# A change to a kernel

A Trainium2 kernel in Tile. Each change is traced through the code before it is run; then its result is given, and at the end why.

## The inputs

From the reference program:

~~~python
D_MODEL = 1024
BATCH = 1
SEQ = 256
DEPTH = 2
GRID_W = 64
CTX_LEN = 256
EPS = 1e-6
ROPE_THETA = 10000.0
Q_BLOCK = 128
LRU_WIDTH = 512
LRU_BLOCKS = 8
LRU_BLOCK = LRU_WIDTH // LRU_BLOCKS
CONV_W = 4
LRU_C = 8.0
MLA_HEADS = 8
MLA_Q_RANK = 256
MLA_KV_RANK = 128
MLA_NOPE = 64
MLA_ROPE = 32
MLA_V = 64
MLA_SCALE = (MLA_NOPE + MLA_ROPE) ** -0.5
GQA_HEADS = 8
GQA_KV_HEADS = 2
GQA_GROUP = GQA_HEADS // GQA_KV_HEADS
GQA_DIM = 64
GQA_SCALE = GQA_DIM ** -0.5
N_BRANCH = 3
BRANCH_W = 512
N_GROUPS = 4
EXPERTS_PER_GROUP = 8
N_EXPERTS = N_GROUPS * EXPERTS_PER_GROUP
TOP_K = 2
D_EXPERT = 256
KV_SIZES = (LRU_WIDTH, MLA_KV_RANK, MLA_ROPE, GQA_KV_HEADS * GQA_DIM, GQA_KV_HEADS * GQA_DIM)
Q_SIZES = (LRU_WIDTH, MLA_Q_RANK, GQA_HEADS * GQA_DIM, N_BRANCH * D_MODEL)
KV_SIDE = LRU_WIDTH + MLA_KV_RANK + MLA_ROPE + 2 * GQA_KV_HEADS * GQA_DIM
D_IN = KV_SIDE + LRU_WIDTH + MLA_Q_RANK + GQA_HEADS * GQA_DIM + N_BRANCH * D_MODEL
~~~

The reference program's inputs, by name, type and shape:

~~~text
x: float32 [1, 256, 1024]
c: float32 [1, 1024]
ctx: float32 [1, 256, 1024]
c_ctx: float32 [1024]
w_mod: float32 [2, 1024, 6144]
b_mod: float32 [2, 6144]
g_mix: float32 [2, 1024]
g_ffn: float32 [2, 1024]
w_in: float32 [2, 1024, 5280]
conv_w: float32 [2, 4, 512]
conv_b: float32 [2, 512]
lru_wa: float32 [2, 2, 8, 64, 64]
lru_ba: float32 [2, 2, 512]
lru_wi: float32 [2, 2, 8, 64, 64]
lru_bi: float32 [2, 2, 512]
lru_lambda: float32 [2, 2, 512]
mla_gq: float32 [2, 256]
mla_wuq: float32 [2, 256, 768]
mla_gkv: float32 [2, 128]
mla_wukv: float32 [2, 128, 1024]
gqa_gq: float32 [2, 64]
gqa_gk: float32 [2, 64]
w_branch: float32 [2, 3, 512, 1024]
w_out: float32 [2, 1024, 1024]
moe_wg: float32 [2, 1024, 4]
moe_bg: float32 [2, 4]
moe_we: float32 [2, 1024, 32]
moe_be: float32 [2, 32]
moe_w1: float32 [2, 32, 1024, 256]
moe_w3: float32 [2, 32, 1024, 256]
moe_w2: float32 [2, 32, 256, 1024]
g_final: float32 [1024]
~~~

## The kernel

This version passes the check below. Parts that the changes do not touch are left out, as marked.

~~~python
import math
import numpy as np
import concourse.bass as bass
import concourse.tile as tile
from concourse import mybir
F32 = mybir.dt.float32
F32R = mybir.dt.float32r
BF16 = mybir.dt.bfloat16
I32 = mybir.dt.int32
AF = mybir.ActivationFunctionType
ALU = mybir.AluOpType
AX = mybir.AxisListType.X
PSUM = bass.MemoryType.PSUM
D, SEQ, CTX, DEPTH = 1024, 256, 256, 2
EPS = 1e-6
CAP = 64
NE = 32
W_BLOCKS = [(0, 256), (256, 256), (512, 160), (672, 256), (928, 256), (1184, 256),
            (1440, 256), (1696, 256), (1952, 256)] + [(2208 + 256 * i, 256) for i in range(12)]
W_OFF = {}
_o = 0
for _c, _n in W_BLOCKS:
    W_OFF[_c] = (_o, _n)
    _o += 8 * _n
CI, CPM, CPG, CON, COH, CTR, CRT, CIO, CSL = 0, 128, 256, 384, 416, 448, 576, 1600, 1856
NC = 1872 + 32
SGM, SGF, SCW, SCB, SBA, SBI, SLM, SGQ, SGKV, SHQ, SHK, SBM, SBR, SWR = (
    0, 8, 16, 32, 36, 44, 52, 60, 62, 63, 64, 65, 113, 114)
NS = 114 + 8 * 36
class Net:
    def __init__(self, tc, ap, dbg=None):
        self.tc, self.nc, self.ap, self.dbg = tc, tc.nc, ap, dbg or {}
        self.fallback, self.nw, self.na = True, 3, (19, 20)
        self.wcnt = self.nx = 0
        self.nb1 = 16
    def ps(self, tag, shape=(128, 512), dt=F32, name=None):
        return self.pp.tile(list(shape), dt, tag=tag, name=name or "ps_" + tag)
    def tiny(self, shape, dt=F32, name="ty"):
        return self.ty.tile(list(shape), dt, name=name)
    def tiny1(self, shape, dt=F32, name="ty"):
        return self.ty1.tile(list(shape), dt, name=name)
    def dump(self, name, ap):
        if name in self.dbg:
            self.nc.sync.dma_start(self.dbg[name], ap)
    def mark(self, name, ins):
        if hasattr(self, "marks"):
            self.marks.append((name, ins.ins.name))
    def dumpi(self, name, i, ap):
        if name in self.dbg:
            self.nc.sync.dma_start(self.dbg[name][:, i, :], ap)
    def wblock(self, src, shape):
        n = self.wcnt % (self.nw + self.nx)
        self.wcnt += 1
        if n < self.nw:
            t = self.wp.tile([128, 2048], F32, tag="w", name="wblk")
        else:
            t = self.mo.tile([128, 2048], F32, tag="wx", name="wblk", bufs=self.nx)
        n = int(np.prod(shape))
        v = t[:, :n]
        if len(shape) == 2:
            v = v.rearrange("p (a b) -> p a b", b=shape[1])
        elif len(shape) == 3:
            v = v.rearrange("p (a b c) -> p a b c", b=shape[1], c=shape[2])
        if src is not None:
            self.nc.sync.dma_start(v, src)
        return v
    def win(self, l, c):
        off, n = W_OFF[c]
        return self.wblock(self.ap["w_in"][l, :, off:off + 8 * n].rearrange("p (k c) -> p k c", c=n), (8, n))
    def rsqrt(self, out, ms, shape):
        v = self.nc.vector
        y, t = out, self.tiny(shape, name="nt")
        v.tensor_scalar(y.bitcast(I32), ms.bitcast(I32), -0.5, 1597463007.0, op0=ALU.mult, op1=ALU.add)
        for _ in range(3):
            v.tensor_tensor(t, y, y, op=ALU.mult)
            v.scalar_tensor_tensor(t, t, -0.5, ms, op0=ALU.mult, op1=ALU.mult)
            v.scalar_tensor_tensor(y, t, 1.5, y, op0=ALU.add, op1=ALU.mult)
    def bcast_rows(self, ps, cols):
        for t, c in enumerate(cols):
            self.nc.tensor.transpose(ps[:, 128 * t:128 * t + 128], c, self.ident)
    def stat(self, p, j, off, T):
        sq = self.sqp.tile([128, 512], F32, tag="sq", name="sq")
        self.nc.scalar.activation(sq[:, :T], self.xT[:, j, off:off + T], AF.Square)
        q = j % 4
        self.nc.tensor.matmul(p[32 * q:32 * q + 32, :T], self.ones32, sq[:, :T], start=j < 4, stop=j >= 4)
    def rows(self):
        return self.sqp.tile([128, 512], F32, tag="rows", name="rows")
    def rstd(self, p, T, rows=None):
        nc, TT = self.nc, T // 128
        if rows is None:
            rows = self.rows()
            nc.vector.tensor_copy(rows[:, :T], p[:, :T])
        pc = self.ps("t", (128, 4, 128))
        for t in range(TT):
            nc.tensor.transpose(pc[:, t, :], rows[:, 128 * t:128 * t + 128], self.ident)
        ss = self.tiny([128, TT], name="ss")
        nc.vector.reduce_sum(ss, pc[:, :TT, :].rearrange("p t (c r) -> p t c r", r=32)[:, :, :, 0], axis=AX)
        ms = self.tiny([128, TT], name="ms")
        nc.vector.tensor_scalar(ms, ss, 1.0 / D, EPS, op0=ALU.mult, op1=ALU.add)
        r = self.tiny([128, TT], name="rs")
        self.rsqrt(r, ms, [128, TT])
        return r
    def rstd_b(self, r, T):
        pb = self.ps("m")
        self.bcast_rows(pb, [r[:, t:t + 1].to_broadcast([128, 128]) for t in range(T // 128)])
        return pb
    def norm(self, pb, off, T, G, SH, j, out):
        nc = self.nc
        for s in range(T // 256):
            r = 1 - s if T == 512 else 0
            c = slice(256 * s, 256 * s + 256)
            nc.vector.scalar_tensor_tensor(out[:, c], self.xT[:, j, off:off + T][:, c], G[:, j, r:r + 1], pb[:, c],
                                           op0=ALU.mult, op1=ALU.mult)
            nc.scalar.activation(out[:, c], out[:, c], AF.Identity, bias=SH[:, j, r:r + 1])
    def norm_split(self, pb, G, SH, j, hi, lo):
        nc = self.nc
        t = self.sqp.tile([128, 512], F32, tag="sq", name="hf")
        for s in range(2):
            c, sh = slice(256 * s, 256 * s + 256), SH[:, j, 1 - s:2 - s]
            nc.vector.scalar_tensor_tensor(t[:, c], self.xT[:, j, c], G[:, j, 1 - s:2 - s], pb[:, c],
                                           op0=ALU.mult, op1=ALU.mult)
            if j % 2:
                nc.scalar.activation(hi[:, c], t[:, c], AF.Identity, bias=sh)
                nc.vector.scalar_tensor_tensor(lo[:, c], t[:, c], sh, hi[:, c].bitcast(F32),
                                               op0=ALU.add, op1=ALU.subtract)
            else:
                nc.scalar.activation(t[:, c], t[:, c], AF.Identity, bias=sh)
        if j % 2 == 0:
            self.split(t, hi, lo, nc.gpsimd)
    def split(self, src, hi, lo, eng=None):
        self.nc.scalar.activation(hi, src, AF.Copy)
        if eng is None:
            self.nc.vector.tensor_tensor(lo, src, hi.bitcast(F32), op=ALU.subtract)
        else:
            self.gtt(lo, src, hi.bitcast(F32), ALU.subtract)
    def gtt(self, out, a, b, op):
        self.nc.gpsimd.tensor_tensor(out, a, b, op=op)
    def gcopy(self, out, a):
        self.nc.gpsimd.tensor_scalar(out, a, 1.0, None, op0=ALU.mult)
    def wsplit(self, w, c0, nk, m=128, eng=None):
        parts = []
        for k0 in range(0, nk, 4):
            t = self.mx.tile([128, 2, 4, 128], F32R, tag="sp", name="spl")
            hi, lo = t[:, 0, :, :m], t[:, 1, :, :m]
            self.split(w[:, k0:k0 + 4, c0:c0 + m], hi, lo, eng)
            parts += [(hi[:, k], lo[:, k]) for k in range(4)]
        return parts
    def dense(self, p, w, x, cs, first=True, last=True, mark=None):
        nk = len(x)
        for k in range(nk):
            (hi, lo), (xh, xl) = w[k], x[k]
            i = self.nc.tensor.matmul(p, hi, xh[:, cs], start=first and k == 0, stop=False)
            if k == 0 and mark:
                self.mark(mark, i)
            self.nc.tensor.matmul(p, hi, xl[:, cs], start=False, stop=False)
            self.nc.tensor.matmul(p, lo, xh[:, cs], start=False, stop=last and k == nk - 1)
    def gr(self, tag, name, dt=F32, shape=(128, 512)):
        return self.mx.tile(list(shape), dt, tag=tag, name=name)
    def gl(self, tag, name, dt=F32):
        return self.mx.tile([128, self.Tq], dt, tag="b" if tag == "a" and self.Tq == 256 else tag, name=name)
    def mod_steps(self, l, b):
        st = {}
        def step(k):
            if k == 0:
                st["p"] = self.ps("d")
            p = st["p"]
            w = self.wblock(self.ap["w_mod"][l, 128 * k:128 * k + 128, 2048 * b:2048 * b + 2048], (2048,))
            for c in range(4):
                self.nc.tensor.matmul(p[32 * c:32 * c + 32, :], self.csil[:, k, :], w[:, 512 * c:512 * c + 512],
                                      start=k == 0, stop=k == 7)
            if k == 7:
                self.mod_end(l, b, p)
        return [lambda k=k: step(k) for k in range(8)]
    def mod_first(self, l):
        nc, st = self.nc, {}
        def step(h, k2):
# ... lines 177 to 180 left out
            if place == "w":
                w = self.wblock(None, (2, 2, 512))
            elif place == "t":
                w = self.gr("lt", "wm", F32, (128, 4, 512)).rearrange("p (a b) c -> p a b c", b=2)
            else:
                w = None
            c0 = 512 * h
            if w is None:
                ws = [[self.gr("z", "wm") for _ in range(2)] for _ in range(2)]
                for i in range(2):
# ... lines 191 to 204 left out
            if k2 < 3:
                return
            v = nc.vector
            m = self.sqp.tile([128, 512], F32, tag="rows", name="mrow")
            v.tensor_copy(m[:, :256], p[:, :256])
            pt = self.ps("t", (128, 4, 128))
            for j in range(2):
                nc.tensor.transpose(pt[:, j, :], m[:, 128 * j:128 * j + 128], self.ident)
            M, sm = self.modT[l], self.small[l]
            dst = M[:, 0:16, :].rearrange("p (s h c j) r -> p h s c j r", h=2, c=2, j=2)[:, h]
            src = pt[:, 0:2].rearrange("p j (s c q) -> p s c j q", s=2, c=2)
            bm = sm[:, SBM:SBM + 16].rearrange("p (s h c j) -> p h s c j", h=2, c=2, j=2)[:, h]
            for i in range(2):
# ... lines 218 to 221 left out
    def mod_end(self, l, b, p):
        nc = self.nc
        m = self.sqp.tile([128, 512], F32, tag="rows", name="mrow")
        nc.vector.tensor_copy(m, p)
        pt = self.ps("t", (128, 4, 128))
        for j in range(4):
            nc.tensor.transpose(pt[:, j, :], m[:, 128 * j:128 * j + 128], self.ident)
        bm = self.small[l][:, SBM + 16 * b:SBM + 16 * b + 16].rearrange("p (c j) -> p c j", j=4)
        src = pt.rearrange("p j (c q) -> p c j q", q=32)
        dst = self.modT[l][:, 16 * b:16 * b + 16, :].rearrange("p (c j) r -> p c j r", j=4)
        for r in range(2):
            nc.vector.tensor_tensor(dst[:, :, :, r], src[:, :, :, r], bm, op=ALU.add)
        M, sm = self.modT[l], self.small[l]
        if b == 0:
            self.gain(M[:, 8:16, :], sm[:, SGM:SGM + 8])
        elif b == 1:
            nc.vector.tensor_scalar(M[:, 16:24, :], M[:, 16:24, :], 0.5, None, op0=ALU.mult)
        else:
            self.gain(M[:, 32:40, :], sm[:, SGF:SGF + 8])
            self.router_cols(l)
    def router_cols(self, l):
        nc, v = self.nc, self.nc.vector
        M, sm = self.modT[l], self.small[l]
        wr = sm[:, SWR:SWR + 288].rearrange("p (k c) -> p k c", c=36)
        for r in range(2 if l == 0 else 1):
            v.tensor_tensor(self.wrg[l][:, r], wr, M[:, 32:40, r:r + 1].to_broadcast([128, 8, 36]), op=ALU.mult)
        p = self.ps("t")
        for k in range(8):
# ... lines 250 to 253 left out
        for r in range(2):
            nc.tensor.transpose(p[:, r, :36], bc[:36, r:r + 1].to_broadcast([36, 128]), self.ident[:36, :36])
        v.tensor_copy(self.rrow[l], p[:, :, :36])
    def gain(self, sc, g):
        for r in range(2):
            self.nc.vector.scalar_tensor_tensor(sc[:, :, r], sc[:, :, r], 1.0, g, op0=ALU.add, op1=ALU.mult)
    def proj(self, tag, w, c0, m, cs, hT, mark=None, xs=None):
        p = self.ps(tag)
        self.dense(p[:m, cs], self.wsplit(w, c0, 8, m), hT, xs or cs, mark=mark)
        return p
    def mixer(self, l, pb):
        nc, tc = self.nc, self.tc
        v, s, g = nc.vector, nc.scalar, nc.gpsimd
        sm, M = self.small[l], self.modT[l]
        full = l == 0
        lo, Tq = (0, 512) if full else (256, 256)
        self.Tq = Tq
        L, A, Z = slice(lo, 512), slice(0, 512), slice(0, Tq)
# ... lines 272 to 282 left out
        def xsplit(kh, i):
            return self.wsplit(w[i // 2][:, 4 * kh:4 * kh + 4], 128 * (i % 2), 4)
        xw = [xsplit(0, i) for i in range(3)]
        hT = []
        for j in range(8):
            hi, lw = self.gr("h", "hTh", F32R), self.gr("h", "hTl", F32R)
            self.norm_split(pb, M[:, 8:16, :], M[:, 0:8, :], j, hi, lw)
            hT.append((hi, lw))
        mods = self.mod_steps(0, 1) + self.mod_steps(0, 2) if full else self.mod_steps(1, 2)
        def domods(n):
            for _ in range(min(n, len(mods))):
                mods.pop(0)()
        bd = []
        for i in range(4):
            t = self.mx.tile([128, 4, 128], F32, tag="z" if full else "a", name="bd")
# ... lines 298 to 319 left out
        wuq = self.mx.tile([128, 2, 768], F32, tag="wuq", name="wuq")
        nc.sync.dma_start(wuq, ap["mla_wuq"][l].rearrange("(k p) c -> p k c", p=128))
        wukv = self.mx.tile([128, 1024], F32, tag="wukv", name="wukv")
# ... lines 323 to 325 left out
        def lru(i2):
            A_, G_ = {}, {}
            T = self.gr("lt", "lt", F32, (128, 4, 512))
# ... lines 329 to 362 left out
        def sq_of(p, cs):
            q = self.sqp.tile([128, 512], F32, tag="sq", name="sqn")
            s.activation(q[:, cs], p[:, cs], AF.Square)
            return q
        def tok_major(rows, parts):
            pc = self.ps("t", (128, 4, 128))
            for t in range(4):
                n = parts(t)
                if n:
                    nc.tensor.transpose(pc[:, t, :n], rows[:n, 128 * t:128 * t + 128], self.ident[:n, :n])
            return pc
        def rope_in(x, n, perm, cs, sn, eng):
            pr = self.ps("m")
            nc.tensor.matmul(pr[:n, :256], perm[:n, :n], x[:n], start=True, stop=True)
            a = self.sqp.tile([128, 512], F32, tag="sq", name="ra")
            v.tensor_tensor(a[:n, :256], pr[:n, :256], sn[:n], op=ALU.mult)
            if eng is v:
                v.tensor_tensor(x[:n], x[:n], cs[:n], op=ALU.mult)
            else:
                self.gtt(x[:n], x[:n], cs[:n], ALU.mult)
            v.tensor_tensor(x[:n], x[:n], a[:n, :256], op=ALU.add)
# ... lines 384 to 390 left out
        rows = self.sqp.tile([128, 512], F32, tag="rows", name="rows")
# ... lines 392 to 408 left out
        ms = self.tiny([128, 4, 2], name="mms")
# ... lines 410 to 414 left out
        pb = self.ps("m")
        self.bcast_rows(pb, [mrs[:, t, 0:1].to_broadcast([128, 128]) for t in range(4)])
        v.tensor_tensor(ckv, ckv, pb, op=ALU.mult)
        self.dump(f"ckv{l}", ckv)
        domods(0 if full else 2)
        gel = []
        def gates(i2):
            w = self.win(l, 928 + 256 * i2)
            for i in (2 * i2, 2 * i2 + 1):
                p = self.proj("acc", w, 128 * (i % 2), 128, L, hT)
                a, x = self.gl("z", "ga"), self.gl("gt", "gx")
                s.activation(x, p[:, L], AF.Copy)
                s.activation(a, p[:, L], AF.Square, scale=0.044715 ** 0.5)
                v.scalar_tensor_tensor(a, a, 1.0, x, op0=ALU.add, op1=ALU.mult)
                s.activation(a, a, AF.Tanh, scale=0.7978845608028654)
                v.scalar_tensor_tensor(a, a, 1.0, x, op0=ALU.add, op1=ALU.mult)
                gel.append(a)
# ... lines 432 to 447 left out
        def merge(b, j, y):
# ... lines 449 to 462 left out
            v.scalar_tensor_tensor(gt, gt, 1.0, pp[:, L], op0=ALU.add, op1=ALU.mult)
            self.gtt(zT[j], zT[j], gt, ALU.add)
            if b == 2:
                hi, lw = self.gl("a", "zh", F32R), self.gl("a", "zl", F32R)
                self.split(zT[j], hi, lw)
                zs[j] = (hi, lw)
        def softmax(pS, n, rs):
            nb = self.tiny([128, 1], name="nb")
            v.reduce_max(nb, pS[:, :n], axis=AX, negate=True)
            v.tensor_tensor(nb, nb, rs, op=ALU.mult)
            P = self.gr("a", "P")
            sm_ = self.tiny([128, 1], name="sm")
            s.activation(P[:, :n], pS[:, :n], AF.Exp, bias=nb, scale=rs, accum_out=sm_)
            r = self.tiny([128, 1], name="r")
            v.reciprocal(r, sm_)
            v.tensor_scalar(P[:, :n], P[:, :n], r, None, op0=ALU.mult)
            return P
        def attend(qk, vcols, po, rs):
            for st in range(t0 // 2, 2):
                nk = 256 * (st + 1)
                Ps = [[], []]
                for hh in range(2):
                    for qt in range(2):
                        pS = self.ps("s")
                        a = 256 * st + 128 * qt - lo
                        n = len(qk[hh])
                        for m, (q_, k_) in enumerate(qk[hh]):
                            nc.tensor.matmul(pS[:, :nk], q_[:, a:a + 128], k_[:, :nk], start=m == 0, stop=m == n - 1)
                        Ps[hh].append(softmax(pS, nk, rs(2 * st + qt, hh)))
                for c2 in range(nk // 256):
                    PT = []
                    for hh in range(2):
                        pt = self.ps("t", (128, 2, 256))
                        for cc in range(2):
                            for qt in range(2):
                                c = 2 * c2 + cc
                                nc.tensor.transpose(pt[:, cc, 128 * qt:128 * qt + 128],
                                                    Ps[hh][qt][:, 128 * c:128 * c + 128], self.ident)
                        t_ = self.gr("a", "PT", F32, (128, 2, 256))
                        s.activation(t_, pt, AF.Copy)
                        PT.append(t_)
                    for cc in range(2):
# ... lines 505 to 508 left out
        def y_split(ys):
            out = []
            for i in range(4):
                hi, lw = self.gl("y", "yh", F32R), self.gl("y", "yl", F32R)
                self.split(ys[:, i], hi, lw)
                out.append((hi, lw))
            return out
        steps = [(0, j) for j in range(8)]
        def fill(y, n):
            for _ in range(n):
                b, j = steps.pop(0)
                merge(b, j, y)
                domods(-(-len(mods) // (24 - 8 * b - j)))
        if full:
            self.mods1 = self.mod_steps(1, 1)
            mods += self.mod_steps(1, 0) + self.mods1[:0]
        y1 = self.gr("lt", "y1", F32, (128, 4, Tq))
        KTs = [[self.gr("a", "KT") for _ in range(2)] for _ in range(2)]
        for k in KTs[0] + KTs[1]:
            self.gcopy(k[64:96, :], kr[:32, :])
        for i in range(4):
# ... lines 530 to 536 left out
            V = self.gr("a", "V", F32, (128, 4, 128))
            p = self.ps("m", (128, 4, 128))
            for t in range(4):
                nc.tensor.matmul(p[:, t, :], ckv[:, 128 * t:128 * t + 128], wukv[:, 512 + 128 * i:640 + 128 * i],
                                 start=True, stop=True)
            s.activation(V, p, AF.Copy)
            QT = [self.gl("a", "QT") for _ in range(2)]
            KT = KTs[i % 2]
# ... lines 545 to 547 left out
            for hh in range(2):
                s.activation(QT[hh][0:64], p[64 * hh:64 * hh + 64, L], AF.Copy)
                h4 = (2 * i + hh) % 4
                self.gcopy(QT[hh][64:96], qr[32 * h4:32 * h4 + 32])
            p2 = self.ps("m")
            nc.tensor.matmul(p2, wukv[:, 128 * i:128 * i + 128], ckv, start=True, stop=True)
            for hh in range(2):
                v.tensor_copy(KT[hh][0:64, :], p2[64 * hh:64 * hh + 64, :])
# ... lines 556 to 566 left out
        pa = self.ps("m")
        nc.tensor.matmul(pa[0:32, :], self.onesh, q, start=True, stop=True)
        rows = self.sqp.tile([128, 512], F32, tag="rows", name="rows")
        v.tensor_copy(rows[:32, :], pa[:32, :])
        pc = tok_major(rows, lambda t: 32)
        ms = self.tiny([128, 4, 2], name="kms")
        v.tensor_scalar(ms, pc[:, :, 0:2], 1.0 / 64, EPS, op0=ALU.mult, op1=ALU.add)
        krs = self.tiny([128, 4, 2], name="krs")
        self.rsqrt(krs, ms, [128, 4, 2])
        rope_in(gk[:, 256:], 128, self.permG, self.cosG, self.sinG, v)
        p = self.proj("acc", w, 128, 128, A, hT)
        gvT = self.gr("a", "gvT")
        s.activation(gvT, p, AF.Copy)
        pb = self.ps("m")
        for t in range(4):
            for hh in range(2):
                nc.tensor.matmul(pb[64 * hh:64 * hh + 64, 128 * t:128 * t + 128],
                                 krs[:, t, hh:hh + 1].to_broadcast([128, 64]), self.ident, start=True, stop=True)
        v.tensor_tensor(gk, gk, pb, op=ALU.mult)
        kh, kl = [[self.gr("a", "gk" + n, F32R) for _ in range(2)] for n in "hl"]
        for kv in range(2):
            r, o = slice(64 * kv, 64 * kv + 64), slice(64 - 64 * kv, 128 - 64 * kv)
            self.split(gk[r], kh[kv][r], kl[kv][r])
            s.activation(kh[kv][o], gk[r], AF.Copy)
            self.gcopy(kl[kv][o], kl[kv][r].bitcast(F32))
        gq = []
        pa = self.ps("m")
        for i in range(4):
# ... lines 595 to 599 left out
            s.activation(x, p[:, L], AF.Identity, scale=self.gqs[l][:, 2:3])
            nc.tensor.matmul(pa[32 * i:32 * i + 32, L], self.onesh, q[:, L], start=True, stop=True)
            gq.append(x)
        rows = self.sqp.tile([128, 512], F32, tag="rows", name="rows")
        v.tensor_copy(rows[:, L], pa[:, L])
        pc = tok_major(rows, lambda t: 128 if t >= t0 else 0)
        ms = self.tiny([128, 4, 8], name="qms")
        v.tensor_scalar(ms[:, t0:].rearrange("p t (c r) -> p t c r", r=2),
                        pc[:, t0:, :].rearrange("p t (c r) -> p t c r", r=32)[:, :, :, 0:2],
                        1.0 / 64, EPS, op0=ALU.mult, op1=ALU.add)
        qrs = self.tiny([128, 4, 8], name="qrs")
        self.rsqrt(qrs[:, t0:], ms[:, t0:], [128, 4 - t0, 8])
        pv_ = self.ps("t", (128, 4, 128))
        for t in range(4):
            nc.tensor.transpose(pv_[:, t, :], gvT[:, 128 * t:128 * t + 128], self.ident)
        gv = self.gr("a", "gv", F32, (128, 4, 128))
        s.activation(gv, pv_, AF.Copy)
        for i in range(4):
            rope_in(gq[i][:, Tq - 256:], 128, self.permG, self.cosG, self.sinG, g)
        steps += [(1, j) for j in range(8)]
        y2 = self.gr("lt", "y2", F32, (128, 4, Tq))
        for i in range(4):
            po = self.ps("o")
            kv = i // 2
            qk = []
            for hh in range(2):
                q = self.gl("a", "qs", F32R)
                r, o = slice(64 * hh, 64 * hh + 64), slice(64 - 64 * hh, 128 - 64 * hh)
                self.split(gq[i][r], q[r], q[o])
                qk.append([(q, kh[kv]), (q[r], kl[kv][r])])
            attend(qk, lambda c, hh: gv[:, c, 64 * kv:64 * kv + 64], po, lambda t, hh: qrs[:, t, 2 * i + hh:2 * i + hh + 1])
            v.tensor_copy(y2[:, i], po[:, L])
            fill(y1, 2)
        y2 = y_split(y2)
        steps += [(2, j) for j in range(8)]
        fill(y2, 8)
        domods(99)
        T2 = 512 if l == 0 else 256
        x2 = 512 - T2
        pst, prt = self.ps("m"), self.ps("o")
        def tail(j):
            self.stat(pst, j, x2, T2)
            for r in range(T2 // 256):
                nc.tensor.matmul(prt[:36, 256 * r:256 * r + 256], self.wrg[l][:, 1 - r if T2 == 512 else 0, j, :],
                                 self.xT[:, j, x2 + 256 * r:x2 + 256 * r + 256], start=j + r == 0, stop=j == 7,
                                 skip_group_check=True)
        for j in range(8):
            if j % 2 == 0:
                w = self.wblock(ap["w_out"][l, :, 2048 * (j // 2):2048 * (j // 2) + 2048]
                                .rearrange("p (k c) -> p k c", c=256), (8, 256))
            p = self.proj("acc", w, 128 * (j % 2), 128, L, zs, f"wo{j}", Z)
            self.residual(j, p, lo, Tq, lo, M[:, 16:24, :])
            if j:
                tail(j - 1)
        tail(7)
        return pst, prt
    def residual(self, j, p, plo, T, xlo, G):
        for s in range(T // 256):
            x = self.xT[:, j, xlo + 256 * s:xlo + 256 * s + 256]
            r = 1 if xlo + 256 * s < 256 else 0
            self.nc.vector.scalar_tensor_tensor(x, p[:, plo + 256 * s:plo + 256 * s + 256], G[:, j, r:r + 1], x,
                                                op0=ALU.mult, op1=ALU.add)
    def route(self, l, p, rs, T):
        nc = self.nc
        v, s, g = nc.vector, nc.scalar, nc.gpsimd
        TT = T // 128
        lt = self.sqp.tile([128, 512], F32, tag="rows", name="lgT")
        s.activation(lt[:36, :T], p[:36, :T], AF.Copy)
        pt = self.ps("t", (128, 4, 128))
        for t in range(TT):
            nc.tensor.transpose(pt[:, t, :36], lt[:36, 128 * t:128 * t + 128], self.ident[:36, :36])
        Lg = self.tiny1([128, TT, 36], name="Lg")
        for t in range(TT):
            r = (1 if t < 2 else 0) if T == 512 else 0
            v.scalar_tensor_tensor(Lg[:, t, :], pt[:, t, :36], rs[:, t:t + 1], self.rrow[l][:, r, :],
                                   op0=ALU.mult, op1=ALU.add)
        gl, el = Lg[:, :, 0:4], Lg[:, :, 4:36]
        def b(x, n):
            return x[:, :, None].to_broadcast([128, TT, n])
        def io(n):
            return self.iota[:, None, :n].to_broadcast([128, TT, n])
        def first(eq, n, nm):
            cand = self.tiny1([128, TT, n], name=nm + "c")
            v.scalar_tensor_tensor(cand, eq, -64.0, io(n), op0=ALU.mult, op1=ALU.add)
            i = self.tiny1([128, TT], name=nm + "i")
            v.tensor_reduce(i, cand, axis=AX, op=ALU.min)
            oh = self.tiny1([128, TT, n], name=nm + "o")
            v.tensor_tensor(oh, cand, b(i, n), op=ALU.is_equal)
            return i, oh
        gm = self.tiny1([128, TT], name="gm")
        v.reduce_max(gm, gl, axis=AX)
        gd = self.tiny1([128, TT, 4], name="gd")
        v.tensor_tensor(gd, gl, b(gm, 4), op=ALU.subtract)
        ge = self.tiny1([128, TT, 4], name="ge")
        s.activation(ge, gd, AF.Exp)
# ... lines 695 to 719 left out
        kp = self.mo.tile([128, 4, TT], F32, tag="kp", name="kp")
# ... lines 721 to 727 left out
        ek = self.mo.tile([128, 2, TT], F32, tag="ek", name="ek")
        for k, i in enumerate((i1, i2)):
            v.scalar_tensor_tensor(ek[:, k, :], gi, 8.0, i, op0=ALU.mult, op1=ALU.add)
        v.tensor_scalar(ek, ek, 576.0, None, op0=ALU.add)
# ... lines 732 to 742 left out
        rk = self.mo.tile([128, 2, TT], F32, tag="rk", name="rk")
# ... lines 744 to 749 left out
        mci = self.mo.tile([128, 1], I32, tag="mci", name="mci")
        v.tensor_scalar(mci, mc, -0.498, None, op0=ALU.add)
        return kp, ek, rk, mci
    def keys(self, kp, ek, rk, T):
        nc, TT = self.nc, T // 128
        v = nc.vector
        a = self.tiny([128, 2, TT], name="ka")
        v.tensor_scalar(a, rk, 0.0, -1e6, op0=ALU.is_lt, op1=ALU.mult)
# ... lines 758 to 762 left out
        kr = self.mo.tile([128, 4, T], F32, tag="krow", name="krow")
        for i in range(4):
            p = self.ps("t")
            self.bcast_rows(p, [kp[:, i, t:t + 1].to_broadcast([128, 128]) for t in range(TT)])
            nc.scalar.activation(kr[:, i, :T], p[:, :T], AF.Copy)
        return kr
    def experts(self, l, T, xlo, hh, kp, krow):
        nc = self.nc
        v, s, g = nc.vector, nc.scalar, nc.gpsimd
        TT = T // 128
        GF = self.modT[l][:, 40:48, :]
        ap = self.ap
        XG, W, H, CB, OB = {}, {}, {}, {}, {}
        def load(P):
            def blk(n, e, k):
                return self.wblock(ap[n][l, e].rearrange("(p k) f -> p k f", k=k), (k, 2048 // k))
            es = (2 * P, 2 * P + 1)
            W[P] = [[blk(n, e, k) for e in es] for n, k in (("moe_w1", 8), ("moe_w3", 8), ("moe_w2", 2))]
        def gather(q):
            kq = self.tiny([128, 2, TT], name="kq")
            v.tensor_scalar(kq, kp[:, 0:2, :], float(-256 * q), None, op0=ALU.add)
            G = self.mo.tile([128, TT, 256], F32R, tag="G", name="G", bufs=1)
# ... lines 785 to 788 left out
            xg = self.mo.tile([128, 8, 256], F32, tag="xg", name="xg", bufs=2)
            for j2 in range(4):
                p = self.ps("acc", (128, 2, 256))
                for jj in range(2):
                    j = 2 * j2 + jj
                    n = 0
                    for part in range(2):
                        for t in range(TT):
                            nc.tensor.matmul(p[:, jj, :], hh[part][:, t, j, :], G[:, t, :],
                                             start=n == 0, stop=n == 2 * TT - 1)
                            n += 1
                s.activation(xg[:, 2 * j2:2 * j2 + 2, :], p, AF.Copy)
            XG[q] = xg
        def combiner(P):
            sid = self.sid[:, P:P + 1]
            Cp = self.mo.tile([128, T], F32R, tag="C", name="C", bufs=4)
# ... lines 805 to 808 left out
            for k in range(2):
                junk = self.sqp.tile([128, 512], F32, tag="sq", name="junk")
# ... lines 811 to 815 left out
        def up(P):
# ... lines 817 to 827 left out
            th = self.mo.tile([128, 256], F32, tag="th", name="th", bufs=2)
            s.activation(th, ph[:, 0, :], AF.Tanh, scale=0.5)
            v.scalar_tensor_tensor(th, th, 1.0, ph[:, 0, :], op0=ALU.add, op1=ALU.mult)
            he = self.mo.tile([128, 256], F32, tag="he", name="he", bufs=2)
            v.scalar_tensor_tensor(he, th, CB[P][1], ph[:, 1, :], op0=ALU.mult, op1=ALU.mult)
            H[P] = he
        def down(P):
            he, ws = H.pop(P), W.pop(P)
            pt = self.ps("t", (128, 2, 128))
            hv = he.rearrange("p (f k) -> p k f", k=2)
            for k in range(2):
                nc.tensor.transpose(pt[:, k, :], hv[:, k, :], self.ident)
            hT = self.mo.tile([128, 2, 128], F32, tag="heT", name="heT", bufs=2)
            v.tensor_copy(hT, pt)
            ob = [self.mo.tile([128, 1024], F32R, tag="ob", name="ob", bufs=6) for _ in range(2)]
            for half in range(2):
# ... lines 844 to 851 left out
        def combine(Ps, tail=None):
            o, c = [OB.pop(P) for P in Ps], [CB.pop(P) for P in Ps]
            m = 2 * len(Ps)
            for j in range(8):
                p = self.ps("acc")
                for n in range(m):
                    nc.tensor.matmul(p[:, :T], o[n // 2][n % 2][:, 128 * j:128 * j + 128], c[n // 2][0][:, :T],
                                     start=n == 0, stop=n == m - 1)
                self.residual(j, p, 0, T, xlo, GF)
                if tail:
                    tail(j)
        for P in range(16):
# ... lines 864 to 871 left out
            if P % 2 == 0:
                if P:
                    down(P - 1)
            elif P < 15:
                if q:
                    combine((2 * q - 2, 2 * q - 1))
# ... lines 878 to 884 left out
    def moe_end(self, l):
        nc = self.nc
        v, s = nc.vector, nc.scalar
        if l < DEPTH - 1:
            p = self.ps("m")
            return lambda j: self.stat(p, j, 0, 512), lambda: v.tensor_copy(self.nrow, p)
        ps = [[self.ps("s"), self.ps("s")], [self.ps("o"), self.ps("m")]]
        def tail(j):
            for t in range(2):
                nc.tensor.transpose(ps[t][j // 4][:, 128 * (j % 4):128 * (j % 4) + 128],
                                    self.xT[:, j, 256 + 128 * t:384 + 128 * t], self.ident)
        def end():
            ss = self.tiny([128, 2, 2], name="fss")
            for t in range(2):
                for h in range(2):
                    sq = self.sqp.tile([128, 512], F32, tag="sq", name="fsq")
                    s.activation(sq, ps[t][h], AF.Square, accum_out=ss[:, t, h:h + 1])
            ms = self.tiny([128, 2], name="fms")
            v.tensor_tensor(ms, ss[:, :, 0], ss[:, :, 1], op=ALU.add)
            v.tensor_scalar(ms, ms, 1.0 / D, EPS, op0=ALU.mult, op1=ALU.add)
            r = self.tiny([128, 2], name="frs")
            self.rsqrt(r, ms, [128, 2])
            for t in range(2):
                ot = self.mo.tile([128, 1024], F32, tag="ob", name="ot", bufs=6)
# ... lines 909 to 914 left out
    def moe(self, l, pst, prt):
        nc, tc = self.nc, self.tc
        v, s = nc.vector, nc.scalar
        T = 512 if l == 0 else 256
        xlo = 512 - T
        TT = T // 128
        M = self.modT[l]
        if l == DEPTH - 1:
            self.grow = self.mo.tile([128, D], F32, tag="grow", name="grow")
            nc.scalar.dma_start(self.grow, self.ap["gfin"].to_broadcast([128, D]))
        rs = self.rstd(pst, T)
        kp, ek, rk, mci = self.route(l, prt, rs, T)
        pb = self.rstd_b(rs, T)
        if l == 0:
            for m in self.mods1[0:]:
                m()
        hh = [self.mo.tile([128, TT, 8, 128], F32R, tag=f"hh{i}", name=f"hh{i}") for i in range(2)]
        for j4 in range(2):
            hb = [self.mo.tile([128, 2, 512], F32, tag="ob", name="hT2", bufs=6) for _ in range(2)]
            hT = [hb[j // 2][:, j % 2, :T] for j in range(4)]
            for j in range(4):
                self.norm(pb, xlo, T, M[:, 32:40, :], M[:, 24:32, :], 4 * j4 + j, hT[j])
            for t in range(TT):
                p = self.ps("acc", (128, 4, 16, 8))
                for jj in range(4):
                    nc.tensor.transpose(p[:, jj], hT[jj][:, 128 * t:128 * t + 128], self.ident)
                hi, lw = [h[:, t, :, 64 * j4:64 * j4 + 64] for h in hh]
                p = p.rearrange("p j a k -> p k (j a)")
                s.activation(hi, p, AF.Copy)
                f = self.sqp.tile([128, 8, 64], F32, tag="sq", name="hraw")
                s.activation(f, p, AF.Copy)
                self.gtt(lw, f, hi.bitcast(F32), ALU.subtract)
        krow = self.keys(kp, ek, rk, T)
        if l < DEPTH - 1:
            self.nrow = self.rows()
        self.experts(l, T, xlo, hh, kp, krow)
        if self.fallback:
# ... lines 952 to 957 left out
    def build(self):
        nc, tc, ap = self.nc, self.tc, self.ap
        v, s, g = nc.vector, nc.scalar, nc.gpsimd
        import contextlib
        es = contextlib.ExitStack()
        with es:
            cp = es.enter_context(tc.tile_pool(name="cp", bufs=1))
            self.ty = es.enter_context(tc.tile_pool(name="ty", bufs=2))
            self.ty1 = es.enter_context(tc.tile_pool(name="ty1", bufs=1))
            sqp = es.enter_context(tc.tile_pool(name="sqp", bufs=1)).tile
            self.sqp = type("SQ", (), {"tile": staticmethod(
                lambda sh, dt, tag, name: sqp(sh, dt, tag=tag, name=name, bufs={"sq": 3, "rows": 1}[tag]))})
            self.wp = es.enter_context(tc.tile_pool(name="wp", bufs=self.nw))
            self.pp = es.enter_context(tc.tile_pool(name="pp", bufs=1, space=PSUM))
# ... lines 972 to 974 left out
            cin = cp.tile([128, 16], F32, name="cin")
            nc.scalar.dma_start(cin, ap["cvec"])
            self.cp = cp
            self.cst = cst = cp.tile([128, NC], F32, name="cst")
            nc.scalar.dma_start(cst[:, :CTR], ap["consts"][:, :CTR])
            self.small = [cp.tile([128, NS], F32, name=f"small{l}") for l in range(DEPTH)]
            nc.scalar.dma_start(self.small[0], ap["small"][0])
            self.ident = cst[:, CI:CI + 128]
            self.permM = cst[:, CPM:CPM + 128]
            self.permG = cst[:, CPG:CPG + 128]
            self.ones32 = cst[:, CON:CON + 32]
            self.onesh = cst[:, COH:COH + 32]
            self.cosM, self.sinM, self.cosG, self.sinG = [cst[:, CRT + 256 * i:CRT + 256 * i + 256] for i in range(4)]
            self.iota = cst[:, CIO:CIO + 256]
            self.sid = cst[:, CSL:CSL + 16]
            th = cp.tile([128, 16], F32, name="cth")
            s.activation(th, cin[:, 0:16], AF.Tanh, scale=0.5)
            v.scalar_tensor_tensor(th, th, 1.0, cin[:, 0:16], op0=ALU.add, op1=ALU.mult)
            self.csil = cp.tile([128, 8, 32], F32, name="csil")
            v.tensor_scalar(self.csil[:, :, 0], th[:, 0:8], 0.5, None, op0=ALU.mult)
            v.tensor_scalar(self.csil[:, :, 1:], th[:, 8:16][:, :, None].to_broadcast([128, 8, 31]), 0.5, None,
                            op0=ALU.mult)
            self.modT = [cp.tile([128, 48, 2], F32, name=f"modT{l}") for l in range(DEPTH)]
            self.wrg = [cp.tile([128, 2 - l, 8, 36], F32, name=f"wrg{l}") for l in range(DEPTH)]
            self.rrow = [cp.tile([128, 2, 36], F32, name=f"rrow{l}") for l in range(DEPTH)]
            self.xT = cp.tile([128, 8, 512], F32, name="xT")
            for l in range(DEPTH):
                with tc.tile_pool(name="mx", bufs=1) as mx:
                    mt = mx.tile
                    nbm = {"h": 16, "y": 8, "z": 8, "a": self.na[l], "b": self.nb1, "lt": 1, "gt": 2, "sp": 3,
                           "wuq": 1, "wukv": 1}
                    self.mx = type("MX", (), {"tile": staticmethod(
                        lambda sh, dt, tag, name, bufs=None: mt(sh, dt, tag=tag, name=name, bufs=nbm[tag]))})
                    if l == 0:
                        pb = self.load_x()
                    else:
                        pb = self.rstd_b(self.rstd(None, 512, self.nrow), 512)
                    pst, prt = self.mixer(l, pb)
                self.dump(f"xm{l}", self.xT)
                with tc.tile_pool(name="mo", bufs=1) as mo:
                    self.mo = mo
                    self.wcnt, self.nx = 0, (4, 7)[l]
                    self.moe(l, pst, prt)
                self.wcnt = self.nx = 0
                self.dump(f"xe{l}", self.xT)
    def load_x(self):
        nc, ap = self.nc, self.ap
        src = [ap["ctx"][0, 0:128], ap["ctx"][0, 128:256], ap["x"][0, 0:128], ap["x"][0, 128:256]]
        pst = self.ps("m")
        xs = []
        for h in range(2):
            for t in range(4):
                x = self.gr("y", "xs")
                nc.sync.dma_start(x, src[t][:, 512 * h:512 * h + 512])
                xs.append(x)
        for j in range(8):
            p = self.ps("acc", (128, 4, 128))
            for t in range(4):
                nc.tensor.transpose(p[:, t, :], xs[4 * (j // 4) + t][:, 128 * (j % 4):128 * (j % 4) + 128], self.ident)
            (nc.vector.tensor_copy if j % 2 else nc.scalar.copy)(self.xT[:, j, :].rearrange("p (t q) -> p t q", q=128), p)
        for j in range(8):
            self.stat(pst, j, 0, 512)
        return self.rstd_b(self.rstd(pst, 512), 512)
    def late_consts(self):
        nc, ap, cp, cst = self.nc, self.ap, self.cp, self.cst
        v = nc.vector
        nc.sync.dma_start(cst[:, CTR:], ap["consts"][:, CTR:])
        nc.sync.dma_start(self.small[1], ap["small"][1])
        self.tri = cp.tile([128, 128], BF16, name="tri")
        v.tensor_copy(self.tri, cst[:, CTR:CTR + 128])
        self.onesb = cp.tile([128, 128], BF16, name="onesb")
        v.memset(self.onesb, 1.0)
        self.lru_sp, self.lru_sn, self.hba, self.hbi, self.gqs = [], [], [], [], []
        for l in range(DEPTH):
            self.prep_cols(cp, l)
    def prep_cols(self, cp, l):
        nc = self.nc
        v, s = nc.vector, nc.scalar
        sm = self.small[l]
        lam = sm[:, SLM:SLM + 8]
        a = cp.tile([128, 8], F32, name=f"la{l}")
        v.tensor_scalar(a, lam, -1.0, None, op0=ALU.mult)
        v.tensor_tensor(a, a, lam, op=ALU.min)
        e = cp.tile([128, 8], F32, name=f"le{l}")
        s.activation(e, a, AF.Exp)
        d = cp.tile([128, 8], F32, name=f"ld{l}")
        v.tensor_scalar(d, e, 2.0, None, op0=ALU.add)
        v.reciprocal(d, d)
        v.tensor_tensor(e, e, d, op=ALU.mult)
        v.tensor_tensor(d, e, e, op=ALU.mult)
        acc = cp.tile([128, 8], F32, name=f"lc{l}")
        n = 8
        v.tensor_scalar(acc, d, 1.0 / (2 * n + 1), 1.0 / (2 * n - 1), op0=ALU.mult, op1=ALU.add)
        for i in range(n - 2, -1, -1):
            v.tensor_tensor(acc, acc, d, op=ALU.mult)
            v.tensor_scalar(acc, acc, 1.0 / (2 * i + 1), None, op0=ALU.add)
        v.tensor_tensor(acc, acc, e, op=ALU.mult)
        m = cp.tile([128, 8], F32, name=f"lm{l}")
        v.tensor_scalar(m, lam, -1.0, 0.0, op0=ALU.mult, op1=ALU.max)
        v.scalar_tensor_tensor(acc, acc, 2.0, m, op0=ALU.mult, op1=ALU.add)
        sp = cp.tile([128, 8], F32, name=f"lsp{l}")
        v.tensor_scalar(sp, acc, 2.0, None, op0=ALU.mult)
        self.lru_sp.append(sp)
        sn = cp.tile([128, 8], F32, name=f"lsn{l}")
        v.tensor_scalar(sn, acc, -4.0, None, op0=ALU.mult)
        self.lru_sn.append(sn)
        hb = cp.tile([128, 16], F32, name=f"hb{l}")
# ... lines 1082 to 1084 left out
        gq = cp.tile([128, 3], F32, name=f"gqs{l}")
# ... lines 1086 to 1088 left out
def _rope(n, rot):
    f32 = np.float32
    rows = n // 64
    row = np.repeat(np.arange(rows), 64).astype(f32)
    col = np.tile(np.arange(64), rows).astype(f32)
    q = rot // 4
    fr = (f32(10000.0) ** (-np.arange(q, dtype=f32) / f32(q))).astype(f32)
    ang = np.concatenate([row[:, None] * fr, col[:, None] * fr], -1)
    return np.cos(ang).astype(f32), np.sin(ang).astype(f32)
def _consts():
# ... lines 1099 to 1110 left out
    c[:, CTR:CTR + 128] = (p[:, None] < p[None, :])
    for i, rot in enumerate((32, 64)):
        cs, sn = _rope(SEQ, rot)
        h = rot // 2
# ... lines 1115 to 1119 left out
def _cols(a):
    a = np.asarray(a)
    return a.reshape(-1, 128).T
def prepare(I):
    I = {k: np.asarray(a) for k, a in I.items()}
# ... lines 1125 to 1128 left out
    for l in range(DEPTH):
# ... lines 1130 to 1150 left out
        wi = I["w_in"][l].reshape(8, 128, -1)
        for c, (off, n) in W_OFF.items():
            w_in[l, :, off:off + 8 * n] = wi[:, :, c:c + n].transpose(1, 0, 2).reshape(128, 8 * n)
        for gi, nm in enumerate(("lru_wa", "lru_wi")):
            for d in range(2):
                for b in range(8):
# ... lines 1157 to 1173 left out
def kernel(**inputs):
    import concourse.bacc as _bacc
    from concourse.bass_utils import run_bass_kernel_spmd as _run
    ins = prepare(inputs)
    nc = _bacc.Bacc("TRN2", target_bir_lowering=False, num_devices=1)
    ap = {k: nc.dram_tensor(k, a.shape, mybir.dt.from_np(a.dtype), kind="ExternalInput").ap() for k, a in ins.items()}
    ap["out"] = nc.dram_tensor("out_0_dram", (1, SEQ, D), F32, kind="ExternalOutput").ap()
    with tile.TileContext(nc) as tc:
        net = Net(tc, ap)
        net.build()
    r = _run(nc, [ins], core_ids=[0])
    return r.results[0]["out_0_dram"]
~~~

## The check

Each version is built for the chip and then run in the instruction-level simulator with its race detector on. The run must end, and the outputs must be finite and agree with the reference within bounds. A version can fail by a data race, a semaphore race, a deadlock, NaN or inf, wrong values, a read of memory that it has not written, or a refusal by the build. The simulator fills memory that was never written with NaN and refuses most reads of bytes that still belong to an earlier tile. Tile gives a tile its slot at its first write; tiles of one tag take their slots in the order in which the code first writes them, while other ready work may be reordered; a deadlock over slots is found when the kernel is built. The race detector takes semaphore waits and drains, with what follows from them, as order. Queue order serves between TensorE's matmuls and transposes, except in the row-tile case below; on another engine it does not order a compute instruction's write after an earlier compute instruction's read, whatever the distance. It also counts as data races, when nothing orders them, two engines on one PSUM bank and 32-partition quadrant, reads included; two matmuls from different row tiles of one tiling mode into one bank and quadrant; and two Pool instructions in which different Q7 cores both read or both write the same 16 partitions, the cores being counted from each operand's start partition. A wait on an engine's compute instruction covers its earlier compute instructions. Most reads of SBUF or PSUM bytes last written under another tensor's name are refused, padding included.

## Change 1, to the kernel above

~~~diff
--- before.py
+++ after.py
@@ -83,20 +83,33 @@
         self.nc.scalar.activation(sq[:, :T], self.xT[:, j, off:off + T], AF.Square)
         q = j % 4
         self.nc.tensor.matmul(p[32 * q:32 * q + 32, :T], self.ones32, sq[:, :T], start=j < 4, stop=j >= 4)
+    def stat_add(self, p, j, off, T):
+        nc = self.nc
+        sq = self.rows() if j == 0 else self.sqp.tile([128, 512], F32, tag="sq", name="sq")
+        nc.scalar.activation(sq[:, :T], self.xT[:, j, off:off + T], AF.Square)
+        if j == 0:
+            self.ssum = sq
+        elif j < 7:
+            self.gtt(self.ssum[:, :T], self.ssum[:, :T], sq[:, :T], ALU.add)
+        else:
+            for t in range(T // 128):
+                for i, q in enumerate((self.ssum, sq)):
+                    nc.tensor.matmul(p[:, t:t + 1], q[:, 128 * t:128 * t + 128], self.ones32[:, :1],
+                                     start=i == 0, stop=i == 1)
     def rows(self):
         return self.sqp.tile([128, 512], F32, tag="rows", name="rows")
-    def rstd(self, p, T, rows=None):
+    def row_sums(self, rows, T):
         nc, TT = self.nc, T // 128
-        if rows is None:
-            rows = self.rows()
-            nc.vector.tensor_copy(rows[:, :T], p[:, :T])
         pc = self.ps("t", (128, 4, 128))
         for t in range(TT):
             nc.tensor.transpose(pc[:, t, :], rows[:, 128 * t:128 * t + 128], self.ident)
         ss = self.tiny([128, TT], name="ss")
         nc.vector.reduce_sum(ss, pc[:, :TT, :].rearrange("p t (c r) -> p t c r", r=32)[:, :, :, 0], axis=AX)
+        return ss
+    def rstd(self, ss, T):
+        TT = T // 128
         ms = self.tiny([128, TT], name="ms")
-        nc.vector.tensor_scalar(ms, ss, 1.0 / D, EPS, op0=ALU.mult, op1=ALU.add)
+        self.nc.vector.tensor_scalar(ms, ss[:, :TT], 1.0 / D, EPS, op0=ALU.mult, op1=ALU.add)
         r = self.tiny([128, TT], name="rs")
         self.rsqrt(r, ms, [128, TT])
         return r
@@ -638,11 +651,15 @@
         x2 = 512 - T2
         pst, prt = self.ps("m"), self.ps("o")
         def tail(j):
-            self.stat(pst, j, x2, T2)
+            self.stat_add(pst, j, x2, T2)
+            if j % 2 == 0:
+                return
             for r in range(T2 // 256):
-                nc.tensor.matmul(prt[:36, 256 * r:256 * r + 256], self.wrg[l][:, 1 - r if T2 == 512 else 0, j, :],
-                                 self.xT[:, j, x2 + 256 * r:x2 + 256 * r + 256], start=j + r == 0, stop=j == 7,
-                                 skip_group_check=True)
+                for i in range(2):
+                    nc.tensor.matmul(prt[64 * i:64 * i + 36, 256 * r:256 * r + 256],
+                                     self.wrg[l][:, 1 - r if T2 == 512 else 0, j - 1 + i, :],
+                                     self.xT[:, j - 1 + i, x2 + 256 * r:x2 + 256 * r + 256], start=j + r == 1,
+                                     stop=j == 7, skip_group_check=True)
         for j in range(8):
             if j % 2 == 0:
                 w = self.wblock(ap["w_out"][l, :, 2048 * (j // 2):2048 * (j // 2) + 2048]
@@ -664,10 +681,13 @@
         v, s, g = nc.vector, nc.scalar, nc.gpsimd
         TT = T // 128
         lt = self.sqp.tile([128, 512], F32, tag="rows", name="lgT")
-        s.activation(lt[:36, :T], p[:36, :T], AF.Copy)
+        for i in range(2):
+            s.activation(lt[64 * i:64 * i + 36, :T], p[64 * i:64 * i + 36, :T], AF.Copy)
         pt = self.ps("t", (128, 4, 128))
         for t in range(TT):
-            nc.tensor.transpose(pt[:, t, :36], lt[:36, 128 * t:128 * t + 128], self.ident[:36, :36])
+            for i in range(2):
+                nc.tensor.matmul(pt[:, t, :36], lt[64 * i:64 * i + 36, 128 * t:128 * t + 128],
+                                 self.ident[64 * i:64 * i + 36, 64 * i:64 * i + 36], start=i == 0, stop=i == 1)
         Lg = self.tiny1([128, TT, 36], name="Lg")
         for t in range(TT):
             r = (1 if t < 2 else 0) if T == 512 else 0
@@ -1008,7 +1028,7 @@
                     if l == 0:
                         pb = self.load_x()
                     else:
-                        pb = self.rstd_b(self.rstd(None, 512, self.nrow), 512)
+                        pb = self.rstd_b(self.rstd(self.row_sums(self.nrow, 512), 512), 512)
                     pst, prt = self.mixer(l, pb)
                 self.dump(f"xm{l}", self.xT)
                 with tc.tile_pool(name="mo", bufs=1) as mo:
@@ -1034,7 +1054,9 @@
             (nc.vector.tensor_copy if j % 2 else nc.scalar.copy)(self.xT[:, j, :].rearrange("p (t q) -> p t q", q=128), p)
         for j in range(8):
             self.stat(pst, j, 0, 512)
-        return self.rstd_b(self.rstd(pst, 512), 512)
+        rows = self.rows()
+        nc.vector.tensor_copy(rows, pst)
+        return self.rstd_b(self.rstd(self.row_sums(rows, 512), 512), 512)
     def late_consts(self):
         nc, ap, cp, cst = self.nc, self.ap, self.cp, self.cst
         v = nc.vector
~~~

### Trace

1. The hunks in order.
- New `stat_add`: a ScalarE Square into the single "rows" slot for j=0 and into "sq" (3 slots) otherwise. GpSimd adds into `self.ssum` for j=1..6. At j=7, N=1 matmuls write `p[:, t:t+1]` in PSUM tag "m".
- `rstd` is split into `row_sums` (transposes into tag "t", then `reduce_sum`) and `rstd(ss, T)`, which reads `ss[:, :TT]`.
- Mixer `tail`: calls `stat_add`. Router matmuls run on odd j only, in pairs, into `prt[0:36]` and `prt[64:100]` (tag "o"), with `start=j + r == 1`.
- `route`: two ScalarE copies fill `lt[0:36]` and `lt[64:100]`. The single transpose becomes two accumulating matmuls into `pt[:, t, :36]` (tag "t").
- `build` and `load_x`: both call `row_sums`, and `load_x` makes its own copy of `pst` into "rows".

2. `load_x` and the layer-1 entry. The sequence of `rows = self.rows()`, `tensor_copy(rows, pst)`, four transposes, `reduce_sum` and `tensor_scalar` is the old body of `rstd` with T=512. `ss` is [128, 4], so `ss[:, :4]` is all of it. `stat` is still used there and in `moe_end`, so rows 0, 32, 64 and 96 carry partial sums as `row_sums` expects. For layer 1, `self.nrow` is written by `v.tensor_copy(self.nrow, p)` before it is read. The instructions emitted on these two paths are unchanged.

3. Does the single "rows" slot deadlock? In the printed code the last mixer tile of the tag before the tail is either the `rows` feeding `qms` or an `mrow` from `mod_end`, flushed by `domods(99)`. Their readers are transposes issued before the tail. `ssum` takes the slot at `tail(0)`, and its last reader is the matmul set at j=7. No printed line between `tail(0)` and `tail(7)` writes another "rows" tile. In `moe`, `rstd(pst, T)` no longer allocates one, so the next is `lgT` in `route`, which follows the release of `ssum`. The `mrow` tiles of `mods1` come after `route` and before `self.nrow`. The chain of holders is linear.

4. `stat_add` by hand, layer 0, T=512, off=0.
- j=0: `ssum[:, :512]` = xT[:,0]².
- j=1: sq in one slot, then ssum += sq on GpSimd.
- j=4: an "sq" slot is reused after the add of j=1 has read it.
- j=7: sq = xT[:,7]², with no add.

The GpSimd operands are all SBUF and all start at partition 0, so core k keeps partitions 16k..16k+15 in every add. The other Pool work printed nearby in `merge` also starts at partition 0. The ScalarE to GpSimd to TensorE order on `ssum` is data dependence on one tile, for which Tile generates the waits. For layer 1, T=256 and off=256, and only columns :256 are written and read.

5. The j=7 matmuls. lhsT is `q[:, 128t:128t+128]` with K=128 and M=128, rhs is `ones32[:, :1]`, and the output is `p[:, t]`. The value at partition m is the sum over features for token 128t+m. For t=0, i=0 starts the group and i=1 adds to it. For t=1, i=0 starts again and clears the bank's bits. The Trainium skill, "PSUM — Partial Sum Buffer", states that such a start clears bits and leaves data. Column 0 is finished by then, so it keeps its value. `rstd` reads `pst[:, :4]` (layer 1: `:2`) on VectorE as its only PSUM input, and those are exactly the written columns. All of these matmuls use 128 rows, so queue order serves. The lines of `_consts` that fill `ones32` are left out; the old code read output row 0 of each quadrant, which is the product with the same column 0.

6. Router accumulation, layer 0. At j=1, r=0, both i have `start` true, since 1+0 == 1. i=0 clears quadrants 0 and 1 (M=36 covers partitions 0–63) and i=1 clears quadrants 2 and 3, so neither clears the other's bits. At j=1, r=1, `start` is false because 2 != 1; columns 256:512 have clear bits in the same bank and quadrants, so the write overwrites. At j=3, 5 and 7 all four matmuls accumulate. Partitions 0:36 hold feature blocks 0, 2, 4, 6 and partitions 64:100 hold blocks 1, 3, 5, 7. `xT[:, j-1]` and `xT[:, j]` have both had their `residual` issued before `tail(j)`. Both matmuls take K=128 from partition 0 and differ only in column tile, so no row-tile rule applies. Layer 1 has r=0 only, with `wrg[1][:, 0]`, inside its shape [128, 1, 8, 36].

7. The copies in `route`. ScalarE reads `p[0:36, :T]` and `p[64:100, :T]`, both fully written in step 6, and writes the same partitions of `lt`. The later matmuls read only those partitions, so the unwritten rows 36:64 and 100:128 are never touched. `ident[64:100, 64:100]` is a diagonal block of a constant loaded in `cst[:, :CTR]`. The arithmetic is the sum of the two transposed halves, which equals the old logits.

8. Are the two matmuls into `pt[:, t, :36]` ordered? For i=0 the operands are `lt[0:36, ...]` and `ident[0:36, 0:36]`, starting at SBUF partition 0 with K=36. For i=1 they are `lt[64:100, ...]` and `ident[64:100, 64:100]`, starting at partition 64 with K=36. The Trainium skill, "TensorE: Matmul & The Clock Gate", states that the row tile position follows the start partition of lhsT and rhs, and that matmuls in distinct row groups run concurrently. These two are therefore different row tiles of the same size. Both write M=128 partitions, columns 128t..128t+35 of `pt`, a tile of 4×128 fp32 = 2048 bytes, which is one bank. All four quadrants of that bank are shared.

For t=0 the PE queue holds i=0 and then i=1; t=1 follows with the same pair, up to t=3. Both are TensorE instructions on one PSUM tile, and Tile gives such a pair queue order only, which the check does not accept across row tiles. The only cross-engine waits are on ScalarE: i=0 waits for the first copy and i=1 for the second. Neither copy depends on matmul i=0, so no chain of waits places i=1 after the completion of i=0. From t=1 on, the row tiles alternate back to back with no wait at all. This is the bank conflict that the check counts as a data race.

9. Remaining places. The `scalar_tensor_tensor` that reads `pt[:, t, :36]` waits on TensorE and has one PSUM input. No new pool tag appears, so space is unchanged. The printed `attend` pair `(q[r], kl[kv][r])` starts at partition 64 for hh=1, but its partner in `pS` is a full 128-row matmul of another tiling mode, so it gives no cover to step 8. The PSUM buffer counts (lines 972–974) and the rest of `route` are left out.

10. Weighing. Steps 2 to 7 close: the slots are acyclic, the accumulation flags are right, every read has a writer, and the values match. The printed operands show no rule that the build must refuse. The one fault is the pair in `route`, two row tiles writing one bank and quadrant with queue order alone. It is present on every schedule and is first met in layer 0 at t=0. The forecast is a data race, a PSUM bank conflict on `pt`.

Verdict before the run: it fails with a data race (chance of passing: 8 in 100).

### Result

The version failed with a data race.

~~~text
PsumBankConflict: PSUM bank conflict (core 0): PE WRITE(ps_t_4650) and the earlier PE WRITE(ps_t_4650) both use PSUM bank 3, partitions 0-31, and nothing orders them: the earlier instruction is PE instruction #2228 and engine PE is only synchronized with PE instructions through #2223. PSUM collision: two Tensor Engine matmuls from different row tiles (stationary operands at SBUF partitions 0 and 64, tiling mode 64x128) write the same PSUM bank quadrant (partitions 0-127 and 0-127) without ordering. The PE array runs different row tiles of one tiling mode concurrently; on trn2 this is NRT error 1004 (PSUM_COLLISION) at 4 or more fp32 columns per matmul and silently wrong sums at 1-2 columns.
Prior Instruction I-4651 :  PE Matmult wait:S[Activation_49]>=412 out=[dt.float32@ps_t_4650_set:[[512, 128], [1, 36]]] in=[dt.float32@cst_75_set:[[1904, 36], [1, 36]], dt.float32@lgT_4647_set:[[512, 36], [1, 128]]] start_tensor_calc=True stop_tensor_calc=False tile_size=(64, 128) tile_position=(0, 0) 
Current Instruction I-4652 :  PE Matmult wait:S[Activation_49]>=413 out=[dt.float32@ps_t_4650_set:[[512, 128], [1, 36]]] in=[dt.float32@cst_75_set+121920:[[1904, 36], [1, 36]], dt.float32@lgT_4647_set+32768:[[512, 36], [1, 128]]] start_tensor_calc=False stop_tensor_calc=True tile_size=(64, 128) tile_position=(64, 0) 
~~~

## Trying a fix

Step 8 of the trace found this fault. I-4651 and I-4652 are the i=0 and i=1 matmuls of `route` at t=0, at tile positions (0, 0) and (64, 0), both writing ps_t_4650 in bank 3. A repair can give both operand pairs one row tile.

~~~diff
--- before.py
+++ after.py
@@ -681,12 +681,12 @@
         v, s, g = nc.vector, nc.scalar, nc.gpsimd
         TT = T // 128
-        lt = self.sqp.tile([128, 512], F32, tag="rows", name="lgT")
+        lt = [self.sqp.tile([128, 512], F32, tag=tag, name="lgT") for tag in ("rows", "sq")]
         for i in range(2):
-            s.activation(lt[64 * i:64 * i + 36, :T], p[64 * i:64 * i + 36, :T], AF.Copy)
+            s.activation(lt[i][:36, :T], p[64 * i:64 * i + 36, :T], AF.Copy)
         pt = self.ps("t", (128, 4, 128))
         for t in range(TT):
             for i in range(2):
-                nc.tensor.matmul(pt[:, t, :36], lt[64 * i:64 * i + 36, 128 * t:128 * t + 128],
-                                 self.ident[64 * i:64 * i + 36, 64 * i:64 * i + 36], start=i == 0, stop=i == 1)
+                nc.tensor.matmul(pt[:, t, :36], lt[i][:36, 128 * t:128 * t + 128],
+                                 self.ident[:36, :36], start=i == 0, stop=i == 1)
         Lg = self.tiny1([128, TT, 36], name="Lg")
         for t in range(TT):
~~~

Both matmuls now take 36 rows from partition 0, so they share one row tile and queue order serves; the sum is the same. The second copy moves partitions 64:100 to 0:36, as the `QT` copies already shift by 64. It takes one of three "sq" slots, whose earlier readers do not depend on it, and adds no space. The remaining risk is a second fault in code that the first run never reached. Chance of passing: 90 in 100.

The patched version passed the check.

The run confirms that two matmuls with both operand pairs starting at partition 0 pass; the patched version was not run on a chip. This cures the fault: one row tile is left, and the paired router matmuls and the accumulation in `pt` stay. It gives up one of the three "sq" slots until the matmuls of `route` have read it. One row tile is one repair, not the only one: writes to separate banks, added afterwards, or a wait or an explicit drain that places each matmul after the end of the one before it on the other row tile, from one t to the next too, would also remove the race.

## Why change 1 failed

The rule that decides the case is in the Trainium skill, "PSUM — Partial Sum Buffer": different row tiles may not write one bank and quadrant at the same time, and software must keep them apart. Before the change, `route` issued one `transpose` per t from partition 0, a single row tile.

A chip would be harmed (not run): that page reports error 1004 from 4 fp32 columns per matmul, and these write 36.

The trace in hindsight. Step 8 decided it, and the message bears out its pair, its row tiles and its two waits on ScalarE only.

Step 5 rested on the left-out `_consts` lines for `ones32`, step 3 on printed "rows" tiles alone, and step 9 on a reading of the tiling mode in `attend`. The patched version keeps `stat_add`, the paired router matmuls and `attend` unchanged and passes, which settles those doubts for the simulator only. Step 3 has one wrong detail: the last step of `fill(y2, 8)` divides by 1 and so runs every remaining entry of `mods`, which leaves `domods(99)` nothing to flush. The `mrow` readers are still issued before the tail, so its conclusion stands. The trace named no second fault, and the run showed none.

To carry over. When a change makes several matmuls write one PSUM bank and quadrant, compare the start partitions of their SBUF operands. Slices of one tiling mode in different row groups, here starting at 0 and 64, are different row tiles, and queue order alone does not keep them apart there.
